# A change to a kernel

A Trainium2 kernel in raw Bass. Each change is traced through the code before it is run; then its result is given, and at the end why.

## The inputs

From the reference program:

~~~python
D_MODEL = 1024
BATCH = 1
SEQ = 512
DEPTH = 2
GRID_W = 64
CTX_LEN = 256
HEAD_DIM = 64
BLOCK = 128
WINDOW = 128
A_HEADS = 4
A_KV_HEADS = 2
B_HEADS = 4
B_KV_HEADS = 2
C_HEADS = 8
C_Q_RANK = 256
C_KV_RANK = 128
C_NOPE_DIM = 64
C_ROPE_DIM = 32
C_V_DIM = 64
D_MIX = (A_HEADS + B_HEADS) * HEAD_DIM + C_HEADS * C_V_DIM
D_FF = 4 * D_MODEL
ROPE_THETA = 10000.0
NORM_EPS = 1e-6
NEG_INF = -1e30
DEEPNORM_ALPHA = (2 * DEPTH) ** 0.25
DEEPNORM_BETA = (8 * DEPTH) ** -0.25
IN_SPLITS = (A_HEADS * HEAD_DIM, A_KV_HEADS * HEAD_DIM, A_KV_HEADS * HEAD_DIM,
             B_HEADS * HEAD_DIM, B_KV_HEADS * HEAD_DIM, B_KV_HEADS * HEAD_DIM,
             C_Q_RANK, C_KV_RANK, C_ROPE_DIM)
IN_OFFSETS = tuple(int(o) for o in np.cumsum(IN_SPLITS)[:-1])
D_IN = int(sum(IN_SPLITS))
F32 = jnp.float32
N_EVEN = (DEPTH + 1) // 2
N_ODD = DEPTH // 2
N_MOD = 6
ATT_WIDTH = D_MODEL // 2
HY_WIDTH = D_MODEL - ATT_WIDTH
ATT_V_DIM = 128
ATT_HEADS = ATT_WIDTH // ATT_V_DIM
def setup_inputs(seed=0):
    out = dict(first_inputs(seed))
    for name, value in second_inputs(seed + 1).items():
        if name != "x":
            out[name + "_2"] = value
    return out
def setup_inputs(seed=0):
    import zlib
    import numpy as np
    out = dict(_drawn_inputs(seed))
    spreads = {}
    factors = {'ctx': 7.382,
     'c_ctx': 2.763,
     'b_mod': 6.613,
     'sink_a': 64.0,
     'q_norm_b': 8.0,
     'k_norm_b': 8.0,
     'mla_q_norm': 8.0,
     'mla_kv_norm': 8.0,
     'w_uq': 5.301,
     'w_uk': 5.691,
     'norm1_g_2': 2.803,
     'mix_b_in_2': 4.504,
     'mix_b_out_2': 46.427,
     'lam_q1_2': 4.934,
     'lam_q2_2': 8.0,
     'lam_k2_2': 8.0,
     'subln_g_2': 21.622,
     'hy_conv_b_2': 8.0,
     'hy_pos_b1_2': 6.779,
     'hy_freq1_2': 8.0,
     'hy_pos_b2_2': 5.454,
     'hy_freq2_2': 8.0,
     'pool_scale_2': 28.977,
     'norm2_g_2': 6.854}
    for name, (base, spread) in spreads.items():
        noise = np.random.default_rng([zlib.crc32(name.encode()), seed]).standard_normal(out[name].shape)
        drawn = base * np.exp(spread * noise) if base else spread * noise
        out[name] = jnp.asarray(drawn.astype(out[name].dtype))
    for name, factor in factors.items():
        out[name] = (out[name] * factor).astype(out[name].dtype)
    return out
~~~

## The kernel

This version passes the check below. Parts that the changes do not touch are left out, as marked.

~~~python
from contextlib import ExitStack
from dataclasses import dataclass
import numpy as np
import concourse.bass as bass
from concourse import mybir
from concourse.alu_op_type import AluOpType as ALU
F32 = mybir.dt.float32
F32R = mybir.dt.float32r
ACT = mybir.ActivationFunctionType
AX = mybir.AxisListType
P = 128
NT = 512
NC = 256
T = NT + NC
NK = 8
# ... lines 16 to 23 left out
LAT = ((0, NT, 0),)
def columns():
    at, n = {}, 0
    def put(name, k):
        nonlocal n
        at[name] = n
# ... lines 30 to 47 left out
MATS = ("ident", "R64", "R32", "bones", "ones")
@dataclass
class Norm:
# ... lines 51 to 53 left out
    centered: bool
    at: object
    def n(self):
        return sum(r[1] for r in self.ranges)
# ... lines 58 to 60 left out
    def wait_ge(self, sem, value):
        if self.passed.get(sem.name, 0) < value:
            self.eng.wait_ge(sem, value)
            self.passed[sem.name] = value
class Signals:
# ... lines 66 to 72 left out
    def up(self, name, key=None, by=1):
        self.count[name] = self.count.get(name, 0) + by
        if key is not None:
            assert (name, key) not in self.value, (name, key)
            self.value[name, key] = self.count[name]
        self.newest[name.split("_")[0]] = (name, self.count[name])
        return self.sem(name), by
    def at(self, name, key):
        if (name, key) in self.value:
            return self.sem(name), self.value[name, key]
        return self.sem(name), (self.known["value"][name, key] if self.known else 0)
    def now(self, name):
        return self.sem(name), self.count.get(name, 0)
# ... lines 86 to 97 left out
        for key in known[0] if known else ():
# ... lines 99 to 101 left out
        before = self.order[-1] if self.order else None
# ... lines 103 to 110 left out
class Tiles:
    def __init__(self):
# ... lines 113 to 115 left out
        self.parts = [(L, part, k) for L in range(4) for part in range(6) for k in range(NK)]
        self.parts.reverse()
# ... lines 118 to 121 left out
    def tile(self, key, hold=0):
# ... lines 123 to 131 left out
    def fill(self, n, upto):
        while n and self.parts and self.parts[-1][0] <= upto:
            L, part, k = self.parts.pop()
            if k == 1:
                self.finish_part()
            self.mods["mod", L, part, k] = len(self.mods)
            self.mod_keys.append(("mod", L, part, k))
            self.mark(("mod", L, part, k))
# ... lines 140 to 145 stand in the diff
                if (L, part) in self.pending:
                    self.finish_part()
                else:
                    self.fill(1, L)
    def until(self, engine, name):
        at = self.come.get(engine, 0)
        self.come[engine] = max(at, self.place[name] + 1)
        return self.entries[at:self.place[name] + 1]
def mlp_order(t, name, L, upto):
    t.tile((name + "fc1", 0))
    t.tile((name + "fc1", 1), 1)
    for q in range(4):
        for m in range(NK):
# ... lines 159 to 161 left out
            if m % 4 != 3:
                t.fill(1, upto)
        t.need(L, 5)
        if q == 3 and upto < 4:
            t.need(upto, 1, 0)
        for m in range(NK):
            t.tile((name + "fc2", 8 * q + m))
            if m % 4 != 3:
                t.fill(1, upto)
    t.mark((name, "end"))
def first_order(t, l):
    name = f"l{l}"
    t.tile((name + "in", 3))
    t.tile((name + "in", 0), 1)
    for n, i in enumerate((3, 0, 4, 1, 5, 2)):
# ... lines 177 to 202 stand in the diff
    t = Tiles()
    t.need(0, 0, 1)
    t.mark("h0")
    first_order(t, 0)
    first_order(t, 1)
    for f in range(4):
        t.tile(("dft", f, 0))
    t.tile(("mixin", 0))
    t.tile(("mixin", 1), 1)
    for n in range(12):
# ... lines 213 to 232 stand in the diff
    for m in range(NK):
# ... lines 234 to 240 stand in the diff
    for q in range(2):
        t.tile(("pool", q))
    mlp_order(t, "s1", 3, 4)
    return t
def program(nc, din, out, known):
# ... lines 246 to 249 left out
    PEQ, ACTQ, DVEQ, POOLQ, SPQ = (Queue(e) for e in (pe, act, dve, pool, sp))
    up, at, now = sig.up, sig.at, sig.now
# ... lines 252 to 256 left out
    XT = [XTt[:, k, :] for k in range(NK)]
# ... lines 258 to 271 left out
    modt = [sb(ctx, [P, 48, 2]) for _ in range(2)]
# ... lines 273 to 277 left out
    ps = [Bank(f"ps{i}", BK[i][:, :], sig) for i in range(3)]
# ... lines 279 to 281 left out
    def mat(n):
        return mats[:, MATS.index(n), :]
# ... lines 284 to 295 left out
    def sp_tiles():
# ... lines 297 to 300 left out
        for _, _, key in sorted(tiles + mods, key=lambda x: x[0:2]):
# ... lines 302 to 317 left out
    def pe_tiles(upto):
        for key in seq.until("pe", upto):
            if key[0] == "mod":
                _, L, part, k = key
# ... lines 322 to 330 left out
            elif key[0] == "turn":
                _, L, part = key
# ... lines 333 to 335 left out
                for h in range(2):
                    ins = pe.transpose(b6.ap[:, P * h:P * h + P], growt[:, P * h:P * h + P], mat("ident"))
                ins.then_inc(*up("pe_turned", (L, part)))
    def act_tiles(upto):
        for key in seq.until("act", upto):
            if key[0] == "mod" and key[3] == NK - 1:
                L, part = key[1:3]
                if L or part:
                    ACTQ.wait_ge(*at("pe_turned", (L, part - 1) if part else (L - 1, 5)))
                ACTQ.wait_ge(*at("pe_mod", seq.mods[key]))
                act.activation(growt[:, :], b7.ap[:, 0:256], ACT.Copy).then_inc(*b7.freed(("mod", L, part), "act"))
            if key not in seq.index:
                continue
            i = seq.index[key]
            for a in range(seq.come.get("hi", 0), min(i + NS - seq.hold[key], len(seq.keys))):
                ACTQ.wait_ge(*at(f"tile_in{a % NR}", a))
                if a >= NS:
                    ACTQ.wait_ge(*at("pe_tile", a - NS))
                act.activation(whi[:, a % NS, :], raw[:, a % NR, :], ACT.Copy).then_inc(*up("act_whi", a))
                seq.come["hi"] = a + 1
    def dve_tiles(upto):
        for key in seq.until("dve", upto):
            if key in seq.index:
                i = seq.index[key]
                for a in range(seq.come.get("lo", 0), min(i + NS - seq.hold[key], len(seq.keys))):
                    DVEQ.wait_ge(*at(f"tile_in{a % NR}", a))
                    DVEQ.wait_ge(*at("act_whi", a))
                    dve.tensor_tensor(wlo[:, a % NR, :], raw[:, a % NR, :], whi[:, a % NS, :].bitcast(F32),
                                      ALU.subtract).then_inc(*up("dve_wlo", a))
                    seq.come["lo"] = a + 1
            elif key[0] == "mod" and key[1] % 2 == 0 and key[2:] == (0, 0):
                dve_condition(key[1] // 2)
            elif key[0] == "turn":
                _, L, part = key
                got = b6.ap[:, 0:256].rearrange("p (h j c) -> p j h c", h=2, j=4)
                bias = v(("b_mod", "ada_b")[L // 2] + str(L % 2), 8 * part, 8).rearrange("p (j h) -> p j h", h=2)
                dst = modt[L % 2][:, 8 * part:8 * part + 8, :].rearrange("p (j h) s -> p j h s", h=2)
                DVEQ.wait_ge(*at("pe_turned", (L, part)))
                for s in range(2):
                    dve.scalar_tensor_tensor(dst[:, :, :, s], got[:, :, :, s], 1.0 if part in (1, 4) else 0.0, bias,
                                             ALU.add, ALU.add).then_inc(*b6.freed(key, "dve"))
# ... lines 377 to 385 left out
    def wait_mod(Q, L, *parts):
        Q.wait_ge(*mod_at(L, max(parts)))
# ... lines 388 to 399 left out
    def dve_prologue():
        DVEQ.wait_ge(*at("act_own", "silu"))
        dve.tensor_scalar(sg, sg, 1.0, 1.0, ALU.add, ALU.mult).then_inc(*up("dve_own"))
        DVEQ.wait_ge(*now("dve_own"))
        dve.reciprocal(sg, sg).then_inc(*up("dve_own"))
        DVEQ.wait_ge(*now("dve_own"))
        dve.tensor_tensor(silu[:, :], sg, cs, ALU.mult).then_inc(*up("dve_own", "silu"))
# ... lines 407 to 417 left out
    def pe_dense(keys, Hh, Hl, hi_at, lo_at, ranges):
        both = []
        for key in keys:
            pe_tiles(key)
            turn[0] += 1
            acc_of[key] = acc = ps[turn[0] % 2]
            both.append((key, acc, *pe_weights(key)))
# ... lines 425 to 437 stand in the diff
        return at("pe_tile", seq.index[key])
    def dve_add_gated(key, k, L, part, ranges):
        acc, x = acc_of[key], XT[k]
        DVEQ.wait_ge(*made(key))
        for o, n, s in ranges:
            ins = dve.scalar_tensor_tensor(x[:, o:o + n], acc.ap[:, o:o + n], mcol(L, part, k, s), x[:, o:o + n],
                                           ALU.mult, ALU.add)
        ins.then_inc(*acc.freed(key, "dve"))
# ... lines 446 to 454 left out
    def act_make_h(tag, Hh, ranges, src, src_at, gcol, scol, update=None):
# ... lines 456 to 473 left out
    def pe_ones(src, ranges, start, stop, which="ones"):
        for o, n, _ in ranges:
            ins = pe.matmul(ps[2].ap[:, o:o + n], mat(which), src[:, o:o + n], start=start, stop=stop)
# ... lines 477 to 482 left out
    def dve_sharp_root(key, d, x, y, n):
# ... lines 484 to 486 left out
        DVEQ.wait_ge(*now("dve_own"))
        DVEQ.wait_ge(*ps[2].after(key))
        dve.tensor_tensor(y, x, y, ALU.mult).then_inc(*up("dve_own"))
        DVEQ.wait_ge(*now("dve_own"))
        dve.tensor_tensor(y, d, y, ALU.add).then_inc(*up("dve_own"))
        DVEQ.wait_ge(*now("dve_own"))
        dve.reciprocal(d, y).then_inc(*up("dve_root", key))
        DVEQ.wait_ge(*at("dve_root", key))
    def pe_shift(N, first_at):
        PEQ.wait_ge(*first_at)
        PEQ.wait_ge(*ps[2].claim(("shift", N.tag)))
        pe_ones(XT[0], N.ranges, True, True).then_inc(*up("pe_sum", ("shift", N.tag)))
    def pe_sums(N, pair):
# ... lines 500 to 505 left out
        ones = mat("ones")[:, 0:32]
        for o, m, _ in N.ranges:
            if N.centered:
                for k in ks:
                    row = 32 * (k % 2)
                    pe.matmul(ps[2].ap[row:row + 32, o:o + m], ones, XT[k][:, o:o + m], start=pair == 0, stop=pair == 3)
# ... lines 512 to 521 left out
    def pe_norm_step(N, m, first_at=None):
        if N.centered and m == 1:
            pe_shift(N, first_at)
        for pair in ({3: (0,), 5: (1,), 7: (2, 3)} if N.centered else {2: (0,), 4: (1,), 6: (2,), 7: (3,)}).get(m, ()):
            pe_sums(N, pair)
    def act_square(N, k):
# ... lines 528 to 531 left out
        act.activation(N.space[k % 3][:, 0:n], XT[k][:, 0:n], ACT.Square).then_inc(*up("act_square", (N.tag, k)))
    def act_norm_step(N, m):
        if N.centered and m == 1:
# ... lines 535 to 537 left out
        for k in ((), (), (0, 1, 2))[m] if N.centered and m < 3 else (m,):
            act_square(N, k)
    def dve_norm_step(N, m):
        n = N.n()
        if not N.centered or m == 0:
            return
        DVEQ.wait_ge(*ps[2].after(("shift", N.tag)))
        if m == 1:
            dve.tensor_tensor(XT[0][:, 0:n], XT[0][:, 0:n], N.space[3][:, 0:n],
                              ALU.subtract).then_inc(*up("dve_shifted", (N.tag, 0)))
        dve.tensor_tensor(XT[m][:, 0:n], XT[m][:, 0:n], N.space[3][:, 0:n], ALU.subtract).then_inc(*up("dve_own"))
        DVEQ.wait_ge(*now("dve_own"))
    def chunks(N):
        return [(c, slice(P * c, P * c + P)) for c in range(N.n() // P)]
    def scale_columns(N):
        c = N.n() // P
        both = scales[:, 0:2 * c].rearrange("p (c t) -> p t c", t=2)
        return both[:, 0, :], both[:, 1, :], *(scales[:, 12 + 6 * i:12 + 6 * i + c] for i in range(5))
    def spread(col):
        return bass.AP(col.tensor, col.offset, [list(col.ap[0]), [0, P]])
    def pe_picks(N):
        S, picks = N.space[3], v("sums_ln" if N.centered else "sums_rms", 0, 2)
        PEQ.wait_ge(*ps[2].after(("sums", N.tag)))
        PEQ.wait_ge(*b6.claim(("picked", N.tag)))
        for c, tokens in chunks(N):
            ins = pe.matmul(b6.ap[:, 2 * c:2 * c + 2], S[:, tokens], picks, start=True, stop=True)
        ins.then_inc(*up("pe_picked", N.tag))
    def pe_spread(N):
        *_, inverse, less = scale_columns(N)
        PEQ.wait_ge(*at("dve_scales", N.tag))
# ... lines 568 to 581 stand in the diff
        return b6.ap[:, P * c:P * c + P] if c < 4 else ps[2].ap[:, T + P * (c - 4):T + P * (c - 3)]
    def act_norm_end(N):
        n = N.n()
        ACTQ.wait_ge(*at("pe_sum", (N.tag, 3)))
        act.activation(N.space[3][:, 0:n], ps[2].ap[:, 0:n], ACT.Copy).then_inc(*ps[2].freed(("sums", N.tag), "act"))
        _, squares, _, variance, root, _, _ = scale_columns(N)
        if N.centered:
# ... lines 589 to 591 left out
        act.activation(root, variance if N.centered else squares, ACT.Sqrt, bias=epsc(EPS)).then_inc(*up("act_root", N.tag))
    def dve_norm_end(N):
        mean, squares, own, variance, root, inverse, less = scale_columns(N)
# ... lines 595 to 597 left out
        if N.centered:
            DVEQ.wait_ge(*b6.after(("picked", N.tag)))
            dve.tensor_tensor(own, mean, mean, ALU.mult).then_inc(*up("dve_own"))
            DVEQ.wait_ge(*now("dve_own"))
            dve.tensor_tensor(variance, squares, own, ALU.subtract).then_inc(*up("dve_variance", N.tag))
        DVEQ.wait_ge(*at("act_root", N.tag))
        if not N.centered:
            dve.reciprocal(inverse, root).then_inc(*up("dve_scales", N.tag))
            return
        dve.reciprocal(inverse, root).then_inc(*up("dve_own"))
        DVEQ.wait_ge(*now("dve_own"))
# ... lines 609 to 619 stand in the diff
            done = b6.freed(("spread", N.tag), "dve") if k == NK - 1 else up("dve_normed", (N.tag, k))
            dve.tensor_tensor(x[:, 0:NT], x[:, 0:NT], b6.ap, ALU.add).then_inc(*done)
        else:
            done = ps[2].freed(("spread", N.tag), "dve") if k == NK - 1 else up("dve_normed", (N.tag, k))
            dve.tensor_tensor(x[:, 0:NT], x[:, 0:NT], ps[2].ap[:, NT:1024], ALU.add).then_inc(*done)
    def normed_at(N, k):
        return spread_read_at(N) if k == NK - 1 else [at("dve_normed", (N.tag, k))]
    def dve_ln_columns(tag, L, n, sh, scl, g, b):
        wait_mod(DVEQ, L, scl, sh)
        for i in range(2 if n > NT else 1):
            m = modt[L % 2][:, 8 * scl:8 * scl + 8, i]
            gains, shifts = small[:, 8 * i:8 * i + 8], small[:, 16 + 8 * i:24 + 8 * i]
            dve.tensor_tensor(gains, m, v(g, 0, 8), ALU.mult).then_inc(*up("dve_own"))
            dve.tensor_tensor(shifts, m, v(b, 0, 8), ALU.mult).then_inc(*up("dve_own"))
            DVEQ.wait_ge(*now("dve_own"))
            dve.tensor_tensor(shifts, shifts, modt[L % 2][:, 8 * sh:8 * sh + 8, i], ALU.add).then_inc(*up("dve_own"))
        dve.tensor_scalar(small[:, 48:56], v(g, 0, 8), ALPHA, 1.0, ALU.mult, ALU.mult).then_inc(*up("dve_own"))
# ... lines 637 to 641 left out
    def ln_h(N, Hh, Hl):
        pe_picks(N)
        pe_spread(N)
# ... lines 645 to 649 left out
    def act_ln_h(N, Hh):
        act_norm_end(N)
        ACTQ.wait_ge(*at("dve_columns", N.tag))
        for k in range(NK):
# ... lines 654 to 657 left out
            for dst, name in ((Hh[:, k, :], "act_hhi"), (N.space[k % 3], "act_h")):
                for o, m, i in N.ranges:
                    ins = act.activation(dst[:, o:o + m], XT[k][:, o:o + m], ACT.Identity, scale=gain_col(k, i),
                                         bias=shift_col(k, i))
                ins.then_inc(*up(name, (N.tag, k)))
    def pool_ln_h(N, Hh, Hl):
# ... lines 664 to 669 left out
        for k in range(NK):
            x = XT[k][:, 0:n]
            pool.tensor_scalar(x, x, small[:, 48 + k:49 + k], small[:, 56 + k:57 + k], ALU.mult,
                               ALU.add).then_inc(*up("pool_x", (N.tag, k)))
    def updated_at(keys, tag, centered):
        def token(k):
            return at("dve_shifted", (tag, 0)) if centered and k == 0 else acc_of[keys[k]].after(keys[k])
        return token
    def mlp(L, name, htag, ranges, Hh, Hl, after, centered, columns=None, beside=None):
        n = sum(r[1] for r in ranges)
        keys = [fc2(name, 3, m) for m in range(NK)]
        with ExitStack() as s:
            Ah, Al = sb(s, [P, NK, n], F32R), sb(s, [P, NK, n], F32R)
            r1 = [sb(s, [P, n]) for _ in range(2)]
            r2 = [sb(s, [P, n]) for _ in range(2)]
            N = Norm(after, ranges, [sb(s, [P, n]) for _ in range(4)], centered, updated_at(keys, after, centered))
# ... lines 686 to 709 left out
    def act_mlp(L, name, n, Ah, r1, r2, N, beside):
        for q in range(4):
            for m in range(NK):
                key, e = fc1(name, q, m), 8 * q + m
                act_tiles((name, "evict", q, m) if e != 0 else fc1(name, 0, 1))
# ... lines 715 to 720 left out
            for m in range(NK):
                act_tiles(fc2(name, q, m))
# ... lines 723 to 725 left out
        act_tiles((name, "end"))
    def dve_mlp(L, name, htag, ranges, n, Ah, Al, r1, r2, N, columns, beside):
        for q in range(4):
            for m in range(NK):
                key, e = fc1(name, q, m), 8 * q + m
                dve_tiles((name, "evict", q, m) if e != 0 else fc1(name, 0, 1))
# ... lines 732 to 741 left out
            for m in range(NK):
                key = fc2(name, q, m)
                dve_tiles(key)
# ... lines 745 to 756 left out
        dve_tiles((name, "end"))
# ... lines 758 to 760 left out
    def regions_of(ap, regions):
        if all(n == regions[0][1] for _, n in regions):
            return [ap[:, 0:len(regions), 0:regions[0][1]]]
        return [ap[:, r, 0:n] for r, (_, n) in enumerate(regions)]
# ... lines 765 to 777 left out
    def pe_turn(tag, u, side, g, p):
        for r, (k0, m) in enumerate(g["regions"]):
            PEQ.wait_ge(*turns[r].claim((tag, u, side)))
            for b in range(m // P):
                ins = pe.transpose(turns[r].ap[:, P * b:P * b + P], p[:, r, P * b:P * b + P], mat("ident"))
# ... lines 783 to 791 left out
    def attend(tag, groups, every, Yh, Yl, operands_at):
        units = [(g, c) for g in groups for c in g["cs"]]
        n = len(units)
        with ExitStack() as s:
            Pb = [sb(s, [P, 2, 384]) for _ in range(4)]
            PT = [[sb(s, [P, 2, 3, P]) for _ in range(2)] for _ in range(2)]
# ... lines 798 to 831 left out
    def act_attend(tag, units, n, every, Pb, PT, Yh):
# ... lines 833 to 840 left out
        def exponentials(u, side):
# ... lines 842 to 846 left out
            parts = list(zip(regions_of(halves(ps[side]), g["regions"]), regions_of(p[:, :, :], g["regions"])))
            for i, (x, y) in enumerate(parts):
                ins = act.activation(y, x, ACT.Exp, bias=row[:, 7:8], accum_out=row[:, 3 + i:4 + i])
            ins.then_inc(*ps[side].freed((tag, u), "act"))
            if "sink" in g:
                i = 3 + len(parts)
# ... lines 853 to 858 left out
        for u in range(n + 2):
# ... lines 860 to 869 left out
            if u < n and u % every == every - 1:
                act_tiles((tag, u))
    def dve_attend(tag, units, n, every, PT, Yh, Yl):
        def maximum(u, side):
# ... lines 874 to 879 left out
            if "mask" in g:
                DVEQ.wait_ge(*at("rest_in", "alt"))
                dve.tensor_tensor(sv[:, 0, 0:384], sv[:, 0, 0:384], g["mask"](c), ALU.add).then_inc(*up("dve_own"))
                DVEQ.wait_ge(*now("dve_own"))
# ... lines 884 to 889 left out
            if not one:
                DVEQ.wait_ge(*now("dve_own"))
# ... lines 892 to 905 left out
        def inverse(u, side):
# ... lines 907 to 910 left out
            if "sink" in g:
                parts = len(regions_of(halves(ps[side]), g["regions"]))
                total = row[:, 6:7]
                DVEQ.wait_ge(*at("act_sink", (tag, u, side)))
                dve.tensor_reduce(total, row[:, 3:4 + parts], AX.X, ALU.add).then_inc(*up("dve_own"))
                DVEQ.wait_ge(*now("dve_own"))
# ... lines 917 to 946 left out
    def diff_attend(tag, qp, kx, Vd, Yh, Yl, operands_at):
# ... lines 948 to 951 left out
        with ExitStack() as s:
# ... lines 953 to 1043 left out
            def dve_diff():
# ... lines 1045 to 1056 left out
                def weights(u):
# ... lines 1058 to 1062 left out
                    DVEQ.wait_ge(*now("dve_own"))
                    dve.tensor_tensor(r1, r1, small[:, 34:35], ALU.mult).then_inc(*up("dve_own"))
                    DVEQ.wait_ge(*now("dve_own"))
# ... lines 1066 to 1115 left out
        Hh, Hl = sb(H_scope, [P, NK, T], F32R), sb(H_scope, [P, NK, T], F32R)
# ... lines 1117 to 1123 left out
    def pe_rotate(key, src, src_at, R):
# ... lines 1125 to 1127 left out
        pe.matmul(b6.ap, mat(R), src[:, 0:NT], start=True, stop=True).then_inc(*up("pe_rot", key))
    def dve_rotate(key, src, src_at, cos, sin, t1, t2, tabs_at):
# ... lines 1130 to 1133 left out
        dve.tensor_tensor(t1[:, 0:NT], src[:, 0:NT], cos, ALU.mult).then_inc(*up("dve_own"))
        DVEQ.wait_ge(*now("dve_own"))
        DVEQ.wait_ge(*b6.after(key))
    def pe_values_in(name, tiles, width, per, Hh, Hl):
        for bank in ps:
            PEQ.wait_ge(*bank.claim((name, "v")))
        for q, key in enumerate(tiles):
            pe_tiles(key)
            i, hi, lo = pe_weights(key)
# ... lines 1143 to 1153 left out
        Hh, Hl = scope["H"]
# ... lines 1155 to 1342 left out
    def expansion(l, half, scope, s):
# ... lines 1344 to 1353 left out
        parts = {"r": (512, 2, False), "q0": (0, 2, False), "q1": (256, 2, False), "k0": (768, 1, True),
# ... lines 1355 to 1357 left out
        def pe_part(p, i, hi, lo):
# ... lines 1359 to 1362 left out
            PEQ.wait_ge(*acc.claim(part_of(p)))
# ... lines 1364 to 1376 left out
        def pe_expand():
            pe_tiles(uv)
            i, hi, lo = pe_weights(uv)
# ... lines 1380 to 1390 left out
            i, hi, lo = pe_weights(uc)
# ... lines 1392 to 1400 left out
        def act_expand():
# ... lines 1402 to 1409 left out
            for p, (iskey, n, scale) in dict(q0=(False, nq, sc), q1=(False, nq, sc), k0=(True, T, 1.0),
                                             k1=(True, T, 1.0)).items():
                acc = acc_of[part_of(p)]
                ACTQ.wait_ge(*part_made(p))
                dst = (kc if iskey else qc)[0:64, 2 * int(p[1]) + 1, :]
                act.activation(dst, acc.ap[64:128, 0:n], ACT.Copy, scale=scale).then_inc(*acc.freed(part_of(p), "act"))
# ... lines 1416 to 1423 left out
        def dve_expand():
# ... lines 1425 to 1429 left out
            for p in ("q0", "q1"):
                acc = acc_of[part_of(p)]
                DVEQ.wait_ge(*part_made(p))
                dve.tensor_scalar(qc[0:64, 2 * int(p[1]), :], acc.ap[0:64, 0:nq], sc, 1.0, ALU.mult,
                                  ALU.mult).then_inc(*acc.freed(part_of(p), "dve"))
            dve_rotate((tag, "rot"), r, acc_of[part_of("r")].after(part_of("r")), COS32, SIN32, t1, t2, at("rest_in", "alt"))
            for p in ("k0", "k1"):
                acc = acc_of[part_of(p)]
                DVEQ.wait_ge(*part_made(p))
                dve.tensor_copy(kc[0:64, 2 * int(p[1]), :], acc.ap[0:64, 0:T]).then_inc(*acc.freed(part_of(p), "dve"))
            for j in range(4):
                rows = slice(32 * j, 32 * j + 32)
                dve.tensor_tensor(qc[64:96, j, 0:NT], t1[rows, 0:NT], t2[rows, 0:NT], ALU.add).then_inc(*up("dve_own"))
# ... lines 1443 to 1468 left out
        N = Norm(f"ln1{l}", qr, [sb(S3, [P, nq]) for _ in range(4)], True,
                 updated_at([(name + "out", m) for m in range(NK)], f"ln1{l}", True))
# ... lines 1471 to 1476 left out
        Hh, Hl = sb(S3, [P, NK, nq], F32R), sb(S3, [P, NK, nq], F32R)
# ... lines 1478 to 1484 left out
        N = mlp(l, name, f"ln1{l}", qr, Hh, Hl, f"ln2{l}", True, columns,
                (lambda s: hyena_filter(s, filt)) if l else None)
# ... lines 1487 to 1526 left out
    def dve_second_h(N, work, rng, ks):
        o, m, s = rng
        DVEQ.wait_ge(*at("pe_spread", N.tag))
        for k in ks:
            if k >= 2:
                DVEQ.wait_ge(*at("act_h", (h_tag(N, rng), k - 2)))
            elif s:
                DVEQ.wait_ge(*at("act_h", (N.tag, NK - 2 + k)))
            last = k == NK - 1 and rng is N.ranges[-1]
            done = ps[2].freed(("spread", N.tag), "dve") if last else up("dve_y", (h_tag(N, rng), k))
            dve.tensor_tensor(work[k % 2][:, 0:m], XT[k][:, o:o + m], ps[2].ap[:, o:o + m], ALU.mult).then_inc(*done)
    def act_second_h(N, L, which, work, Hh, rng, ks):
        o, m, s = rng
        tag, sh = h_tag(N, rng), 0 if which == 1 else 3
        ACTQ.wait_ge(*at("dve_columns", (L, f"norm{which}_g")))
        ACTQ.wait_ge(*mod_at(L, sh))
        for k in ks:
            ACTQ.wait_ge(*y_at(N, rng, k))
            act.activation(Hh[:, k, o:o + m], work[k % 2][:, 0:m], ACT.Identity, scale=gain_col(k, s),
                           bias=mcol(L, sh, k, s)).then_inc(*up("act_hhi", (tag, k)))
            if k >= 3:
                ACTQ.wait_ge(*at("pool_hlo", (tag, k - 3)))
            elif s:
                ACTQ.wait_ge(*at("pool_hlo", (N.tag, NK - 1)))
            act.activation(work[2 + k % 3][:, 0:m], work[k % 2][:, 0:m], ACT.Identity, scale=gain_col(k, s),
                           bias=mcol(L, sh, k, s)).then_inc(*up("act_h", (tag, k)))
# ... lines 1553 to 1560 left out
    def second_mlp(L, N, after, columns):
        with ExitStack() as S:
            Hh, Hl = sb(S, [P, NK, NT], F32R), sb(S, [P, NK, NT], F32R)
            with ExitStack() as s:
                work = [sb(s, [P, NT]) for _ in range(5)]
# ... lines 1566 to 1577 left out
    def hyena_filter(s, filt):
# ... lines 1579 to 1585 left out
        parts = ((hsh, hsl, ALU.add), (hdh, hdl, ALU.subtract))
# ... lines 1587 to 1592 left out
        def pe_filter(t):
# ... lines 1594 to 1607 left out
            elif t == 20:
                PEQ.wait_ge(*at("dve_lam", "products"))
                PEQ.wait_ge(*b6.claim(("hy", "lam")))
                pe.matmul(b6.ap[:, 0:2], mat("ones")[0:64, :], pr, start=True, stop=True).then_inc(*up("pe_hy", "lam"))
# ... lines 1612 to 1614 left out
        def act_half(tc, n):
            ACTQ.wait_ge(*at("pool_f", (tc, n)))
            act.activation(parts[n][0][:, tc, :], c[:, :], ACT.Copy).then_inc(*up("act_fhi", (tc, n)))
# ... lines 1618 to 1637 left out
        def dve_sine_argument(j, b, f):
# ... lines 1639 to 1644 left out
            dve.tensor_scalar(kk, arg, 1.0 / (2 * np.pi), MAGIC, ALU.mult, ALU.add).then_inc(*up("dve_own"))
            DVEQ.wait_ge(*now("dve_own"))
            dve.tensor_scalar(kk, kk, MAGIC, 1.0, ALU.subtract, ALU.mult).then_inc(*up("dve_own"))
            DVEQ.wait_ge(*now("dve_own"))
            for turn_ in PI2:
                dve.scalar_tensor_tensor(arg, kk, -turn_, arg, ALU.mult, ALU.add).then_inc(*up("dve_own"))
                DVEQ.wait_ge(*now("dve_own"))
# ... lines 1652 to 1657 left out
            dve.tensor_tensor(wide(a[:, :]), wide(ps[2].ap[:, 0:512]), dec[tc], ALU.mult).then_inc(*up("dve_own"))
# ... lines 1659 to 1667 left out
        def dve_filter(t):
# ... lines 1669 to 1680 left out
            elif t == 21:
                DVEQ.wait_ge(*b6.after(("hy", "lam")))
                dve.tensor_tensor(small[:, 34:35], small[:, 33:34], small[:, 32:33], ALU.subtract).then_inc(*up("dve_own"))
                DVEQ.wait_ge(*now("dve_own"))
# ... lines 1685 to 1699 left out
    def between_blocks(N, M, filt, Kc, Ks, work, Hh, Hl):
        hsh, hsl, hdh, hdl = filt
        lat, ctx2 = M.ranges
        def pe_transform(f):
            key = ("dft", f, 0)
            pe_tiles(key)
            i, hi, lo = pe_weights(key)
            acc = ps[f % 2]
            PEQ.wait_ge(*acc.claim(key))
# ... lines 1709 to 1786 left out
    def hyena_projections(x0, u, htag, Hh, Hl, pb, t):
# ... lines 1788 to 1805 left out
        def dve_hy():
            dve_tiles(("mixin", 1))
            for n in range(12):
# ... lines 1809 to 1813 left out
                DVEQ.wait_ge(*now("dve_own"))
                dve.scalar_tensor_tensor(dst, b[:, 1:NT + 1], v("cw", 12 + ch), dst, ALU.mult,
                                         ALU.add).then_inc(*up("dve_own"))
                DVEQ.wait_ge(*now("dve_own"))
# ... lines 1818 to 1833 left out
    def long_convolution(x0, u, Kc, Ks, uh, ul):
        Yh, Yl = uh, ul
        with ExitStack() as s:
# ... lines 1837 to 1842 left out
            def pe_conv():
                for tc in range(4):
                    acc = ps[tc % 2]
                    PEQ.wait_ge(*acc.claim(("hy", "u", tc)))
                    PEQ.wait_ge(*at("dve_u", 3))
                    for j in range(4):
                        ins = pe.transpose(acc.ap[:, P * j:P * j + P], u[:, j, P * tc:P * tc + P], mat("ident"))
                    ins.then_inc(*up("pe_hy", ("u", tc)))
                for f in range(4):
                    key = ("dft", f, 1)
                    pe_tiles(key)
                    i, hi, lo = pe_weights(key)
                    acc = ps[f % 2]
                    PEQ.wait_ge(*acc.claim(key))
                    for j in range(2):
                        for k in range(4):
                            PEQ.wait_ge(*at("act_uhi", k))
                            PEQ.wait_ge(*ps[k % 2].after(("hy", "u", k)))
                            for w_, h in ((hi, uh), (hi, ul), (lo, uh)):
                                ins = pe.matmul(acc.ap[:, 512 * j:512 * j + 512],
                                                w_[:, 512 * j + P * k:512 * j + P * k + P], h[:, k, :],
                                                start=k == 0 and w_ is hi and h is uh, stop=k == 3 and w_ is lo)
# ... lines 1865 to 1867 left out
                for n_, q in enumerate((0, 2, 1, 3)):
                    pe_tiles(("idft", q))
                    i, hi, lo = pe_weights(("idft", q))
# ... lines 1871 to 1873 left out
                    for j in range(4):
                        for k in range(2):
                            for w_, h in ((hi, Fh), (lo, Fh), (hi, Fl)):
                                ins = pe.matmul(banks[j], h[:, 2 * q + k, P * j:P * j + P], w_[:, 512 * k:512 * k + 512],
                                                start=n_ == 0 and k == 0 and w_ is hi and h is Fh,
                                                stop=n_ == 3 and k == 1 and h is Fl)
                    ins.then_inc(*up("pe_tile", i))
            def act_conv():
# ... lines 1882 to 1884 left out
                for f in range(4):
                    act_tiles(("dft", f, 1))
# ... lines 1887 to 1889 left out
                for q in (0, 2, 1, 3):
                    act_tiles(("idft", q))
# ... lines 1892 to 1894 left out
            def dve_conv():
# ... lines 1896 to 1899 left out
                for f in range(4):
                    key = ("dft", f, 1)
                    dve_tiles(key)
# ... lines 1903 to 1907 left out
                    dve.tensor_tensor(a, Uc, Kc[:, f, :], ALU.mult).then_inc(*up("dve_own"))
                    dve.tensor_tensor(b, Us, Ks[:, f, :], ALU.mult).then_inc(*up("dve_own"))
                    dve.tensor_tensor(c, Uc, Ks[:, f, :], ALU.mult).then_inc(*up("dve_own"))
                    dve.tensor_tensor(d, Us, Kc[:, f, :], ALU.mult).then_inc(*ps[f % 2].freed(key, "dve"))
                    DVEQ.wait_ge(*now("dve_own"))
                    DVEQ.wait_ge(*ps[f % 2].after(key))
                    if f == 0:
                        dve.tensor_copy(tmp[2][0:1, :], tmp[1][0:1, :]).then_inc(*up("dve_own"))
                        DVEQ.wait_ge(*now("dve_own"))
                        dve.memset(tmp[1][0:1, :], 0.0).then_inc(*up("dve_own"))
                        dve.memset(tmp[3][0:1, :], 0.0).then_inc(*up("dve_own"))
                        DVEQ.wait_ge(*now("dve_own"))
# ... lines 1920 to 1926 left out
                for q in (0, 2, 1, 3):
                    dve_tiles(("idft", q))
# ... lines 1929 to 1945 left out
    def diff_projections(Hh, Hl, htag, qp, kx, Vd):
        with ExitStack() as s:
            rb, (t1, t2) = ([sb(s, [P, NT]) for _ in range(2)] for _ in range(2))
# ... lines 1949 to 1953 left out
            def pe_qk():
                pe_dense([("mixin", 12)], Hh, Hl, *h_parts(htag), LAT)
                for i in range(13, 20):
                    pe_dense([("mixin", i)], Hh, Hl, *h_parts(htag + "c" * (i >= 16)), LAT if i < 16 else BOTH)
# ... lines 1958 to 1960 left out
            def act_qk():
                load("bv_in", [(bv[:, :], din["b_v"])])
                for i in range(12, 24):
                    act_tiles(("qk", "evict", i) if i < 20 else ("mixin", i))
            def dve_evict(i):
                acc, r = acc_of["mixin", i], rb[i % 2]
                dve_tiles(("qk", "evict", i))
# ... lines 1968 to 1970 left out
                if i < 16:
                    dve.tensor_scalar(r[:, :], acc.ap[:, 0:NT], v("b_q", i - 12), 0.125, ALU.add,
                                      ALU.mult).then_inc(*acc.freed(("mixin", i), "dve"))
                else:
                    dve.tensor_scalar(r[:, :], acc.ap[:, 0:NT], v("b_k", i - 16), 1.0, ALU.add,
                                      ALU.mult).then_inc(*up("dve_own"))
                    dve.tensor_scalar(kx[:, i - 16, NT:T], acc.ap[:, NT:T], v("b_k", i - 16), 1.0, ALU.add,
                                      ALU.mult).then_inc(*acc.freed(("mixin", i), "dve"))
# ... lines 1979 to 1983 left out
            def dve_qk():
# ... lines 1985 to 1989 left out
                for q in range(4):
                    dve_tiles(("mixin", 20 + q))
# ... lines 1992 to 1999 left out
    def mixer_layer(N, SF, filt):
        L = 2
        SF.close()
        S = ExitStack()
        with ExitStack() as here:
            pb, t = [sb(here, [P, NT + 2]) for _ in range(2)], sb(here, [P, NT])[:, :]
        qp, kx, Vd = sb(S, [P, 4, NT]), sb(S, [P, 4, T]), sb(S, [P, 6, 512])
        Kc, Ks = sb(S, [P, 4, 512]), sb(S, [P, 4, 512])
        with ExitStack() as here:
            M = Norm("h2", BOTH, [sb(here, [P, T]) for _ in range(4)], False, lambda k: at("act_x", (N.tag, k)))
        x0, u = sb(S, [P, 4, NT]), sb(S, [P, 4, NT])
        with ExitStack() as SH:
            Hh, Hl = sb(SH, [P, NK, T], F32R), sb(SH, [P, NK, T], F32R)
            with ExitStack() as s:
                work = [sb(s, [P, NT]) for _ in range(5)]
# ... lines 2015 to 2017 left out
            between_blocks(N, M, filt, Kc, Ks, work, Hh, Hl)
# ... lines 2019 to 2026 left out
        N = Norm("s0h", LAT, [sb(S, [P, NT]) for _ in range(4)], False, updated_at(keys, "s0h", False))
# ... lines 2028 to 2030 left out
    def mixer_output(L, Yah, Yal, Yhh, Yhl, N):
        def pe_mixout():
            for token in (at("act_hyhi", 3), at("dve_hylo", 3), at("act_yhi", ("diff", 3)), b6.after(("diff", "head", 3))):
                PEQ.wait_ge(*token)
            for m in range(NK):
# ... lines 2036 to 2038 left out
                acc_of[key] = acc = ps[turn[0] % 2]
                i, hi, lo = pe_weights(key)
                PEQ.wait_ge(*acc.claim(key))
                for k in range(NK):
                    xh, xl = ((Yah, Yal) if k < 4 else (Yhh, Yhl))
                    for n, (w, h) in enumerate(((hi, xh), (hi, xl), (lo, xh))):
                        ins = pe.matmul(acc.ap[:, 0:NT], w[:, P * k:P * k + P], h[:, k % 4, :], start=k == 0 and n == 0,
# ... lines 2046 to 2048 left out
        def act_mixout():
            act.activation(scales[:, 47:48], epsc(EPS), ACT.Sqrt).then_inc(*up("act_own"))
            for m in range(NK):
                act_tiles(("mixout", m))
                act_norm_step(N, m)
        def dve_mixout():
            dve_tiles("diff end")
            wait_mod(DVEQ, L, 2)
            dve.tensor_tensor(small[:, 24:32], modt[0][:, 16:24, 0], v("b_out", 0, 8), ALU.mult).then_inc(*up("dve_own"))
            DVEQ.wait_ge(*now("dve_own"))
            for m in range(NK):
                x = XT[m][:, 0:NT]
                dve.tensor_scalar(x, x, small[:, 24 + m:25 + m], 1.0, ALU.add, ALU.mult).then_inc(*up("dve_own"))
                DVEQ.wait_ge(*now("dve_own"))
                dve_tiles(("mixout", m))
                if m == 7:
                    dve_rms_gain(L, "norm2_g", 4)
                dve_add_gated(("mixout", m), m, L, 2, LAT)
# ... lines 2067 to 2069 left out
    def pool_layer(N):
        L = 3
        with ExitStack() as S:
            Hh, Hl = sb(S, [P, NK, NT], F32R), sb(S, [P, NK, NT], F32R)
            M = Norm("s1h", LAT, [sb(S, [P, NT]) for _ in range(4)], False,
                     lambda k: pooled_bank(k).after(("pool", k)))
            work = [sb(S, [P, NT]) for _ in range(5)]
            V = [sb(S, [P, 4, 256]) for _ in range(2)]
# ... lines 2078 to 2080 left out
            act_pool(L, N, M, Hh, work, V, bands)
            dve_pool(L, N, work, V)
            pool_second_h(N, work, Hh, Hl, LAT[0])
# ... lines 2084 to 2086 left out
    def pe_pool(N, M, Hh, Hl, V, bands):
        hh, hl = h_parts(N.tag)
        def products(g):
            pe_tiles("pool out")
            pe_tiles(("pool", g // 2))
            i, hi, lo = pe_weights(("pool", g // 2))
# ... lines 2093 to 2096 left out
            for c in range(4):
                for kk in range(2):
                    ws = slice(512 * (g % 2) + 256 * kk, 512 * (g % 2) + 256 * kk + 256)
                    for n, (h, w) in enumerate(((Hh, hi), (Hh, lo), (Hl, hi))):
                        ins = pe.matmul(ps[g % 2].ap[:, 256 * c:256 * c + 256], h[:, 2 * g + kk, P * c:P * c + P], w[:, ws],
                                        start=kk == 0 and n == 0, stop=kk == 1 and n == 2)
            ins.then_inc(*(up("pe_tile", i) if g % 2 else up("pe_pool", ("v", g))))
        def pooled(g):
            PEQ.wait_ge(*at("bands_in", 0))
            PEQ.wait_ge(*ps[g % 2].after(("pool v", g)))
            for m in range(2):
                k = 2 * g + m
                acc = pooled_bank(k)
                PEQ.wait_ge(*acc.claim(("pool", k)))
                for c in range(4):
                    first, seen, end = max(0, P * c - 8), P * c + 8 if c else 0, min(NT, P * c + 136)
                    for o, e in ((first, seen), (seen, end)):
                        if e > o:
                            ins = pe.matmul(acc.ap[:, o:e], V[g % 2][:, c, P * m:P * m + P],
# ... lines 2116 to 2119 left out
        pe_spread(N)
# ... lines 2121 to 2127 left out
    def act_pool(L, N, M, Hh, work, V, bands):
        def product(g):
            ACTQ.wait_ge(*product_made(g))
            if g >= 2:
                ACTQ.wait_ge(*at("pe_pool", ("y", 2 * g - 3)))
            act.activation(V[g % 2][:, 0:2, :], ps[g % 2].ap[:, 0:512].rearrange("p (c n) -> p c n", c=2),
                           ACT.Copy).then_inc(*ps[g % 2].freed(("pool v", g), "act"))
        load("bands_in", [(bands[:, :, :, :], din["bands"])])
# ... lines 2136 to 2147 stand in the diff
        product(3)
        for k in range(2, NK):
            act_norm_step(M, k)
    def dve_pool(L, N, work, V):
        def product(g):
            DVEQ.wait_ge(*product_made(g))
            if g >= 2:
                DVEQ.wait_ge(*at("pe_pool", ("y", 2 * g - 3)))
            dve.tensor_copy(V[g % 2][:, 2:4, :], ps[g % 2].ap[:, 512:1024].rearrange(
                "p (c n) -> p c n", c=2)).then_inc(*ps[g % 2].freed(("pool v", g), "dve"))
        def update(k):
            x = XT[k][:, 0:NT]
            DVEQ.wait_ge(*at("pe_pool", ("y", k)))
            dve.scalar_tensor_tensor(x, pooled_bank(k).ap, small[:, 24 + k:25 + k], x, ALU.mult,
                                     ALU.add).then_inc(*pooled_bank(k).freed(("pool", k), "dve"))
        dve_tiles("pool out")
        wait_mod(DVEQ, L, 2)
        dve.tensor_tensor(small[:, 24:32], modt[1][:, 16:24, 0], v("pool_scale", 0, 8),
# ... lines 2166 to 2178 stand in the diff
        product(3)
        for k in range(2, NK):
            update(k)
        dve_rms_gain(L, "norm2_g", 4)
    def first_h(scope):
        Hh, Hl = scope["H"]
        tmp = scope["cells"]
        def src(k):
            return XT[k]
# ... lines 2188 to 2194 left out
        act_tiles("h0")
        dve_tiles("h0")
        for Q in (ACTQ, POOLQ):
            Q.wait_ge(*mod_at(0, 1))
        act_make_h("h0", Hh, BOTH, src, src_at, gain, shift,
                   lambda k: act.activation(XT[k], XT[k], ACT.Copy, scale=ALPHA))
# ... lines 2201 to 2203 left out
    def final_norm(N):
        begin_stage()
        pe_picks(N)
        pe_spread(N)
        act_norm_end(N)
        dve_norm_end(N)
        DVEQ.wait_ge(*at("pe_spread", N.tag))
        for k in range(NK):
            x = XT[k][:, 0:NT]
# ... lines 2213 to 2223 left out
    N, SF, _ = first_layer(0, scope, "h0")
# ... lines 2225 to 2228 left out
    N = pool_layer(mixer_layer(*first_layer(1, scope, "ln20")))
# ... lines 2230 to 2248 left out
    for L in range(4):
# ... lines 2250 to 2255 left out
def constants():
# ... lines 2257 to 2288 left out
    for g, w in enumerate((2, 4, 8, 16)):
        lo, hi = np.maximum(t - w // 2, 0), np.minimum(t + w - w // 2, NT)
        full = ((t[:, None] >= lo) & (t[:, None] < hi)) / (hi - lo) - np.eye(NT)
# ... lines 2292 to 2304 left out
    C, S = np.cos(a), np.sin(a)
# ... lines 2306 to 2311 left out
def layout(i):
# ... lines 2313 to 2363 left out
    for L in range(4):
# ... lines 2365 to 2368 left out
    for l in range(2):
# ... lines 2370 to 2379 left out
        both = []
        for h in range(2):
            nope = [np.concatenate([96 * (4 * h + 2 * p + j) + r(64) for j in range(2)]) for p in range(2)]
            rope = np.concatenate([96 * (4 * h + j) + 64 + r(32) for j in range(4)])
            both.append(np.concatenate([tile(uq, x) for x in (*nope, rope)] + [uk[:, 256 * h:256 * h + 256]], 1))
        d[f"l{l}uc"] = stack(both)
# ... lines 2386 to 2415 left out
~~~

## The check

Each version is built for the chip and then run in the instruction-level simulator with its race detector on. The run must end, and the outputs must be finite and agree with the reference within bounds. A version can fail by a data race, a semaphore race, a deadlock, NaN or inf, wrong values, a read of memory that it has not written, or a refusal by the build. The simulator fills memory that was never written with NaN and refuses most reads of bytes that still belong to an earlier tile.

## Change 1, to the kernel above

~~~diff
--- before.py
+++ after.py
@@ -140,6 +140,9 @@
             if k == NK - 1:
                 self.pending.append((L, part))
             n -= 1
+    def whole(self, upto):
+        while self.parts and self.parts[-1][2]:
+            self.fill(1, upto)
     def need(self, L, *parts):
         for part in parts:
             while (L, part) not in self.finished:
@@ -177,26 +180,26 @@
         if n > 1:
             t.tile((name + "in", i))
         t.mark((name, "evict", i))
-        t.fill(1, l)
+        t.fill(1, l + 1)
     for i in (6, 7, 8, 9, 10, 11):
         t.tile((name + "in", i))
     units = 4 * (2 if l else 3) * 2
     for u in range(units):
-        t.fill(1, l)
+        t.fill(1, l + 1)
         t.mark((f"attAB{l}", u))
     for half in range(2):
         t.tile((name + "uv", half))
         t.tile((name + "uc", half))
         units = 2 * (2 if l else 3) * 2
         for u in range(1, units, 2):
-            t.fill(1, l)
+            t.fill(1, l + 1)
             t.mark((f"attC{l}{half}", u))
     t.need(l, 2)
     for m in range(NK):
         if m == 5:
             t.need(l, 4, 3)
         t.tile((name + "out", m))
-        t.fill(2, l)
+        t.fill(1 if l else 2, l + 1)
     t.mark((name, "ln1"))
     mlp_order(t, name, l, l + 1)
 def tile_order():
@@ -213,20 +216,21 @@
         if n > 1:
             t.tile(("mixin", n))
         t.mark(("hy", "evict", n))
-        t.fill(1, 2)
+        t.fill(1, 3)
     t.mark("hy in end")
     for n in range(12, 20):
         t.tile(("mixin", n))
         t.mark(("qk", "evict", n))
-        t.fill(1, 2)
+        t.fill(1, 3)
     for q in range(4):
         t.tile(("mixin", 20 + q))
+    t.whole(3)
     for f in range(4):
         t.tile(("dft", f, 1))
     for q in (0, 2, 1, 3):
         t.tile(("idft", q))
     for u in range(16):
-        t.fill(1, 2)
+        t.fill(1, 3)
         t.mark(("diff", u))
     t.need(2, 2)
     t.mark("diff end")
@@ -234,7 +238,7 @@
         if m == 5:
             t.need(2, 4, 3)
         t.tile(("mixout", m))
-        t.fill(1, 2)
+        t.fill(1, 3)
     mlp_order(t, "s0", 2, 3)
     t.need(3, 2, 4, 3)
     t.mark("pool out")
@@ -425,13 +429,15 @@
             PEQ.wait_ge(*acc.claim(key))
         for k in range(NK):
             PEQ.wait_ge(*hi_at(k))
-            PEQ.wait_ge(*lo_at(k))
             ws = slice(P * k, P * k + P)
             for key, acc, i, hi, lo in both:
-                for w, h in ((hi, Hh), (hi, Hl), (lo, Hh)):
+                for w in (hi, lo):
                     for o, m, _ in ranges:
-                        ins = pe.matmul(acc.ap[:, o:o + m], w[:, ws], h[:, k, o:o + m],
-                                        start=k == 0 and w is hi and h is Hh, stop=k == NK - 1 and w is lo)
+                        pe.matmul(acc.ap[:, o:o + m], w[:, ws], Hh[:, k, o:o + m], start=k == 0 and w is hi, stop=False)
+            PEQ.wait_ge(*lo_at(k))
+            for key, acc, i, hi, lo in both:
+                for o, m, _ in ranges:
+                    ins = pe.matmul(acc.ap[:, o:o + m], hi[:, ws], Hl[:, k, o:o + m], start=False, stop=k == NK - 1)
                 if k == NK - 1:
                     ins.then_inc(*up("pe_tile", i))
     def made(key):
@@ -568,14 +574,15 @@
         PEQ.wait_ge(*ps[2].claim(("spread", N.tag)))
         for c, tokens in chunks(N):
             ins = pe.matmul(ps[2].ap[:, tokens], spread(inverse[:, c:c + 1]), mat("ident"), start=True, stop=True)
-        if not N.centered:
-            ins.then_inc(*up("pe_spread", N.tag))
-            return
-        if N.n() > NT:
+        if N.centered and N.n() > NT:
             PEQ.wait_ge(*b6.claim(("spread", N.tag)))
-        for c, tokens in chunks(N):
-            ins = pe.matmul(less_of(N, c), spread(less[:, c:c + 1]), mat("ident"), start=True, stop=True)
+            for c in (4, 5):
+                ins = pe.matmul(less_of(N, c), spread(less[:, c:c + 1]), mat("ident"), start=True, stop=True)
         ins.then_inc(*up("pe_spread", N.tag))
+        if N.centered:
+            for c in range(4):
+                ins = pe.matmul(less_of(N, c), spread(less[:, c:c + 1]), mat("ident"), start=True, stop=True)
+            ins.then_inc(*up("pe_less", N.tag))
     def less_of(N, c):
         if N.n() == NT:
             return ps[2].ap[:, NT + P * c:NT + P * c + P]
@@ -609,11 +616,18 @@
         dve.scalar_tensor_tensor(less, mean, -1.0, inverse, ALU.mult, ALU.mult).then_inc(*up("dve_scales", N.tag))
     def spread_read_at(N):
         return [ps[2].after(("spread", N.tag))] + ([b6.after(("spread", N.tag))] if N.centered and N.n() > NT else [])
+    def dve_scaled(N, k):
+        x, n = XT[k], N.n()
+        DVEQ.wait_ge(*at("pe_spread", N.tag))
+        dve.tensor_tensor(x[:, 0:n], x[:, 0:n], ps[2].ap[:, 0:n], ALU.mult).then_inc(*up("dve_scaled", (N.tag, k)))
     def dve_normalize(N, k):
         x, n = XT[k], N.n()
-        DVEQ.wait_ge(*at("pe_spread", N.tag))
-        dve.tensor_tensor(x[:, 0:n], x[:, 0:n], ps[2].ap[:, 0:n], ALU.mult).then_inc(*up("dve_own"))
-        DVEQ.wait_ge(*now("dve_own"))
+        if k == 0:
+            dve_scaled(N, 0)
+        if k < NK - 1:
+            dve_scaled(N, k + 1)
+        DVEQ.wait_ge(*at("pe_less", N.tag))
+        DVEQ.wait_ge(*at("dve_scaled", (N.tag, k)))
         if n > NT:
             done = ps[2].freed(("spread", N.tag), "dve") if k == NK - 1 else up("dve_own")
             dve.tensor_tensor(x[:, NT:T], x[:, NT:T], ps[2].ap[:, T:1024], ALU.add).then_inc(*done)
@@ -2136,12 +2150,11 @@
         act_norm_end(N)
         act_tiles("pool out")
         act_tiles(("pool", 0))
-        act_second_h(N, L, 1, work, Hh, LAT[0], range(0, 4))
+        act_tiles(("pool", 1))
+        act_second_h(N, L, 1, work, Hh, LAT[0], range(0, 6))
         product(0)
-        act_tiles(("pool", 1))
-        act_second_h(N, L, 1, work, Hh, LAT[0], range(4, 6))
+        act_second_h(N, L, 1, work, Hh, LAT[0], range(6, NK))
         product(1)
-        act_second_h(N, L, 1, work, Hh, LAT[0], range(6, NK))
         product(2)
         act_norm_step(M, 0)
         act_norm_step(M, 1)
@@ -2166,13 +2179,12 @@
                           ALU.mult).then_inc(*up("dve_own", "pool gate"))
         dve_norm_end(N)
         dve_tiles(("pool", 0))
-        dve_second_h(N, work, LAT[0], range(0, 4))
+        dve_tiles(("pool", 1))
+        dve_second_h(N, work, LAT[0], range(0, 6))
         product(0)
-        dve_tiles(("pool", 1))
-        dve_second_h(N, work, LAT[0], range(4, 6))
-        product(1)
         dve_second_h(N, work, LAT[0], range(6, NK))
         DVEQ.wait_ge(*at("dve_own", "pool gate"))
+        product(1)
         product(2)
         update(0)
         update(1)
~~~

### Trace

1. The diff, in order.
 - `Tiles.whole(upto)` is new. It pops modulation entries until the next entry has k == 0.
 - `first_order` fills modulation up to `l + 1` instead of `l`, with one entry per "out" tile when l is 1. It affects `mods`, bank b7, the turns through b6, and `modt`.
 - `tile_order` fills up to 3 in the mixer, calls `t.whole(3)` before the second dft pass, and fills up to 3 at "mixout".
 - `pe_dense` runs hi·Hh and lo·Hh first, waits on `lo_at(k)`, then runs hi·Hl into ps[0] or ps[1].
 - `pe_spread` signals `pe_spread` after the inverse columns. It sends most `less` columns later under the new name `pe_less`.
 - `dve_scaled` is new, with key `("dve_scaled", (N.tag, k))`. `dve_normalize` runs one multiply ahead.
 - `act_pool` and `dve_pool` move the call for `("pool", 1)` ahead of every `second_h` call, and the ranges become 0..5 and 6..7.

2. `whole`. Can it spin for ever? `fill(1, 3)` pops only when `self.parts[-1][0] <= upto`. L is at most 3, so each trip pops one entry. It stops at k == 0 or an empty list. It ends.

3. Early fills and `modt`. Layer 1 filling L = 2 writes `modt[0]`, which held layer 0. The last printed readers of layer 0's columns are gated adds on DVE through `mcol(L, part, k, s)`, and DVE also writes `dst` in its `turn` branch, behind its wait on `pe_turned`. L = 3 overwrites layer 1's columns in `modt[1]` in the same way during the mixer. `wait_mod` and `mod_at` look values up by (L, part). The b6 and b7 uses inside attention are in lines left out. No fault shows in the printed lines.

4. `pe_dense`, with two keys and ranges (0,512), (512,256). At k=0, `start` is true only for `w is hi`, once per range. The ranges lie in different 2 KiB banks of the 4 KiB accumulator, so one start does not clear the other's written-bits. lo·Hh and hi·Hl add with start False. At k=7 the final hi·Hl carries `stop`, and `ins.then_inc(*up("pe_tile", i))` stands on each key's last matmul. The Trainium skill's TensorE page states that matmuls start and end in program order, so the increment also covers the reads of lo. Closed.

5. `pe_spread` with n = 512. The inverse goes to `ps[2][:, 0:512]`, one bank. `less` goes to 512:1024, the next bank. DVE may multiply from the first while PE writes the second, so no bank is shared. With n = 768 the inverse fills 0:768, and `less` chunks 4 and 5 go to 768:1024, sharing a bank with inverse columns 512:768. Those two chunks come before the `pe_spread` increment, and chunks 0 to 3 go to b6, claimed beforehand. Closed by the printed order.

6. `dve_normalize`. k=0 issues scaled(0) and scaled(1), waits for `pe_less` and for `dve_scaled` 0, then adds. k=3 issues scaled(4), waits for 3, adds. k=7 issues none and waits for 7, which was recorded at k=6. Each key is created once. `pe_less` follows `pe_spread` on PE with no wait between, so DVE cannot hold PE back. Uncentered norms return no `pe_less`, and `dve_second_h` asks only for `pe_spread`. Closed.

7. `act_pool`. ACT now runs `act_tiles(("pool", 0))`, `act_tiles(("pool", 1))`, then `act_second_h(... range(0, 6))`. For a key at index i the loop is `for a in range(seq.come.get("hi", 0), min(i + NS - seq.hold[key], len(seq.keys)))`, with `if a >= NS: ACTQ.wait_ge(*at("pe_tile", a - NS))`. Let `("pool", 0)` have index j; then `("pool", 1)` has j+1, since `for q in range(2): t.tile(("pool", q))` places them together. `hold` defaults to 0 for both.

8. For `("pool", 0)` the last a is j+NS-1, so ACT waits for pe_tile of j-1, the last tile of the s0 MLP. That needs nothing from this layer's h. For `("pool", 1)` the range adds a = j+NS, so ACT waits for pe_tile of j, which is `("pool", 0)` itself. Does the `min` with `len(seq.keys)` cut it off? `mlp_order(t, "s1", 3, 4)` puts 32 fc1 and 32 fc2 tiles after it. NS is in lines left out, but a stage of more than 64 slots of `whi` would be 64 × 1024 × 4 bytes, 256 KiB per partition, above the 224 KiB on the skill's SBUF page. So the term survives. Could an earlier call have already passed it? `seq.come["hi"]` reaches at most j+NS before this key, so a = j+NS is still open.

9. Who raises pe_tile of j? In `products(g)`: `ins.then_inc(*(up("pe_tile", i) if g % 2 else up("pe_pool", ("v", g))))`. Tile `("pool", 0)` serves g = 0 and 1, so the increment is on the last matmul of `products(1)`. Those matmuls read `h[:, 2 * g + kk, ...]`, that is Hh and Hl rows 2 and 3, and `products(0)` reads rows 0 and 1.

10. Who writes those rows? Hh is allocated in `pool_layer` and filled only by `act_second_h`, through `up("act_hhi", (tag, k))`. On ACT those activations now sit behind the wait of step 8. The PE waits themselves are in lines left out, 2093 to 2096, but without them the matmuls would read memory ACT has not yet written; `hh, hl = h_parts(N.tag)` fetches the tokens for them.

11. Does the meaning of `hold` confirm this? `t.tile((name + "fc1", 1), 1)` gives hold 1 to a tile whose PE work runs jointly with the tile before it, so its prefetch stops one short and does not wait for that neighbour. `("pool", 1)` has no such hold. In the earlier code `act_tiles(("pool", 1))` followed `act_second_h(range(0, 4))` and `product(0)`, so rows 0 to 3 existed and `products(1)` could finish.

12. DVE. `dve_tiles(("pool", 1))` waits for `act_whi` of a = j+NS, which ACT issues only after the same wait, and `dve_second_h` stands behind it. So DVE also stops, and `work` is never filled for ACT. The circle is ACT → pe_tile of `("pool", 0)` → `products(1)` → act_hhi 2, 3 → ACT.

13. Weighing. The reordered sums, the split spread and the look-ahead multiply close on printed lines, and the early fills show no fault. The pool reorder makes ACT wait for a tile whose consumer needs ACT's own later output, on every schedule. The forecast is a hang in the pool layer.

Verdict before the run: it deadlocks (chance of passing: 4 in 100).

### Result

The version deadlocked.

~~~text
DeadlockException: Deadlock detected!
simulate(): machine quiescent with 16 timeline(s) still parked — deadlock:
  Core 0: PE waits for ACT, ACT waits for PE.
  Core 0: PE is stuck at I-24677 (EventSemaphore, just before kernel.py:2115):
~~~

## Trying a fix

Steps 7 to 12 found it. Line 2115 falls, by the diff's +14 shift, on the matmul in `products`: PE lacks ACT's rows, ACT lacks PE's tile. Both `("pool", 1)` calls must follow rows 0 to 3; after `product(0)` keeps the widened ranges.

~~~diff
--- before.py
+++ after.py
@@ -2151,7 +2151,7 @@
         act_tiles("pool out")
         act_tiles(("pool", 0))
-        act_tiles(("pool", 1))
         act_second_h(N, L, 1, work, Hh, LAT[0], range(0, 6))
         product(0)
+        act_tiles(("pool", 1))
         act_second_h(N, L, 1, work, Hh, LAT[0], range(6, NK))
         product(1)
@@ -2180,7 +2180,7 @@
         dve_norm_end(N)
         dve_tiles(("pool", 0))
-        dve_tiles(("pool", 1))
         dve_second_h(N, work, LAT[0], range(0, 6))
         product(0)
+        dve_tiles(("pool", 1))
         dve_second_h(N, work, LAT[0], range(6, NK))
         DVEQ.wait_ge(*at("dve_own", "pool gate"))
~~~

Rows 0 to 5 now precede the wait, so `products(1)` can finish and raise pe_tile of `("pool", 0)`. As in the passing kernel, both tile calls precede rows 6 and 7 and `product(1)`, so no later event is newly required. No space or count changes. What remains is the untested end of the run: left-out lines of the second MLP and final norm, or wrong values from earlier reorderings. That risk looks small. Chance of passing: 88 in 100.

The patched version passed the check.

The pass confirms that this order ends the cycle and gives right values in the simulator; it was not run on a chip. It cures the fault and gives up one part of the change: slot preparation for `("pool", 1)` ahead of rows 0 to 5 and `product(0)`. The widened ranges stay. Neither hunk was run alone. That PE lacks ACT's rows rests partly on the left-out waits in `products`.

## Why change 1 failed

A queue may wait for a release only if the work that raises that release needs nothing issued later on the same queue, directly or through another queue. Here `if g % 2` puts the `pe_tile` increment on the odd product, and `act_tiles` waits for it. Before the change, `act_second_h(N, L, 1, work, Hh, LAT[0], range(0, 4))` stood ahead of the call and protected it.

The Trainium skill's hang-debugging page lists unsatisfiable semaphore waits as a cause of hangs, so a chip would hang too.

The trace in hindsight. The forecast was right, by the real cause. Steps 7 to 9 decided it, and they hold. The recount agrees: 64 × 1024 × 4 bytes is 256 KiB, above 224 KiB, and 64 tiles follow `("pool", 1)`.

Step 12 names rows 2 and 3; PE, whose `products(0)` needs rows 0 and 1, likely parks there first, and those rows are unwritten too.

Step 10's PE waits were in left-out lines; the message shows a semaphore wait before that matmul. Step 11 reads the sense of `hold` from few printed lines. Step 3 left its attention uses open; the patched version keeps those early fills and passes.

To carry over. When a call that waits is moved ahead of work on the same queue, work out which release it waits for (for a prefetch, the one that its last slot needs), and check that the work raising that release needs nothing issued later on that queue, directly or through another queue.
